# A change to a kernel

A Trainium2 kernel in Tile. Each change is traced through the code before it is run; then its result is given, and at the end why.

## The inputs

From the reference program:

~~~python
D_MODEL = 2048
BATCH = 1
SEQ = 1024
DEPTH = 1
DEC_BATCH = 8
DEC_SEQ = 8
PAST_LEN = 8192
PAGE_SIZE = 128
C_CONV = D_MODEL // 4
CONV_K = 31
DN_HEAD_DIM = 128
DN_HEADS = D_MODEL // 256
DN_WIDTH = DN_HEADS * DN_HEAD_DIM
DN_CONV_K = 4
DN_CHUNK = 64
MEM_HEADS = 4
MEM_HEAD_DIM = D_MODEL // 16
MEM_WIDTH = MEM_HEADS * MEM_HEAD_DIM
MEM_TOKENS = 256
MIX_WIDTH = C_CONV + DN_WIDTH + MEM_WIDTH
IN_SPLIT_SIZES = (C_CONV, C_CONV, C_CONV, 3 * DN_WIDTH, DN_WIDTH, DN_HEADS, DN_HEADS, MEM_WIDTH, MEM_WIDTH)
N_IN = 3 * C_CONV + 4 * DN_WIDTH + 2 * DN_HEADS + 2 * MEM_WIDTH
DEEPNORM_ALPHA = (2 * DEPTH) ** 0.25
DEEPNORM_BETA = (8 * DEPTH) ** -0.25
LN_EPS = 1e-5
NORM_EPS = 1e-6
kernel_name = "hymba_conformer_gdn_memory_step"
_first_inputs = setup_inputs
_narrow_inputs = setup_inputs
~~~

The reference program's inputs, by name, type and shape:

~~~text
x_prompt: float32 [1, 1024, 2048]
x_sample: float32 [8, 8, 2048]
mem_prompt: float32 [1, 256, 2048]
state_conv: float32 [1, 8, 30, 512]
state_qkv_conv: float32 [1, 8, 3, 3072]
state_delta: float32 [1, 8, 8, 128, 128]
cache_mem_k: float32 [1, 8, 256, 4, 128]
cache_mem_v: float32 [1, 8, 256, 4, 128]
w_in: float32 [1, 2048, 6672]
conv_w: float32 [1, 31, 512]
conv_b: float32 [1, 512]
conv_ln_g: float32 [1, 512]
conv_ln_b: float32 [1, 512]
qkv_conv_w: float32 [1, 4, 3072]
a_log: float32 [1, 8]
dt_bias: float32 [1, 8]
delta_norm_w: float32 [1, 128]
w_mem_k: float32 [1, 2048, 512]
w_mem_v: float32 [1, 2048, 512]
w_out: float32 [1, 2048, 2048]
ln_g: float32 [1, 2048]
ln_b: float32 [1, 2048]
~~~

## The kernel

This version passes the check below. Parts that the changes do not touch are left out, as marked.

~~~python
from collections import deque
from contextlib import ExitStack
import concourse.bass as bass
import concourse.tile as tile
from concourse import mybir
from concourse._compat import with_exitstack
F32 = mybir.dt.float32
F32R = mybir.dt.float32r
AF = mybir.ActivationFunctionType
ALU = mybir.AluOpType
AX = mybir.AxisListType
PSUM = bass.MemoryType.PSUM
DRAM = bass.MemoryType.DRAM
P = 128
KT = 16
NH = 8
DEPTH = 1
ALPHA = (2 * DEPTH) ** 0.25
LN_EPS = 1e-5
NORM_EPS = 1e-6
WB = 4
KEEP = 1
NSPLIT = 4 * 2 * 52 + 32 + 8 * KT
QSCALE = 128 ** -0.5
NTOK = (576, 512)
BANKS = (((0, 288), (288, 288)), ((0, 512),))
COL_GLU_A, COL_GLU_B, COL_CGATE = 0, 4, 8
COL_Q, COL_K, COL_V, COL_DGATE = 12, 20, 28, 36
COL_MQ, COL_MGATE = 44, 48
def ct_order():
    order = []
    for h in range(NH):
        order += [COL_K + h, COL_Q + h, COL_V + h, COL_DGATE + h]
    for j in range(4):
        order += [COL_GLU_A + j, COL_GLU_B + j]
    order += [COL_MQ + j for j in range(4)]
    order += [COL_MGATE + j for j in range(4)]
    order += [COL_CGATE + j for j in range(4)]
    return order
class Model:
    def __init__(self):
        self.clk = dict(PE=0.0, ACT=0.0, DVE=0.0, POOL=0.0, SP=0.0, DMA=0.0)
        self.rt = {}
    @staticmethod
    def key(x):
        return getattr(x, "tensor", x).name
    def ready(self, tiles):
        return max([self.rt.get(self.key(t), 0.0) for t in tiles], default=0.0)
    def run(self, eng, cost, out, ins):
        t = max(self.clk[eng], self.ready(ins))
        end = t + cost
        self.clk[eng] = end
        for o in out:
            k = self.key(o)
            self.rt[k] = max(self.rt.get(k, 0.0), end + 170)
def _free(x):
    n = 1
    for d in x.shape[1:]:
        n *= d
    return n
class Proxy:
    def __init__(self, model, name, eng):
        self._m, self._n, self._e = model, name, eng
# ... lines 64 to 96 left out
    def __init__(self, model):
        self.q = []
        self.m = model
    def add(self, g):
        self.q.append([g, ()])
# ... lines 102 to 126 left out
    def drain(self, cond):
        idle = 0
        while cond():
            if self.tick() == 0:
                self.m.clk["PE"] += 200
                idle += 1
                if idle > 5000:
                    raise RuntimeError("side work stuck")
@with_exitstack
def hybrid_step(ctx, tc, I, O):
    nc = tc.nc
    md = Model()
    act, dve, pool, pe, sp = (
        Proxy(md, n, e)
        for n, e in (("ACT", nc.scalar), ("DVE", nc.vector), ("POOL", nc.gpsimd), ("PE", nc.tensor), ("SP", nc.sync))
    )
    xp = ctx.enter_context(tc.tile_pool(name="xp", bufs=1))
    rawp = ctx.enter_context(tc.tile_pool(name="rawp", bufs=5))
    wp = ctx.enter_context(tc.tile_pool(name="wp", bufs=WB))
    psm = ctx.enter_context(tc.tile_pool(name="psm", bufs=4, space=PSUM))
    pss = ctx.enter_context(tc.tile_pool(name="pss", bufs=4, space=PSUM))
    drp = ctx.enter_context(tc.tile_pool(name="drp", bufs=1, space=DRAM))
    sctx = ExitStack()
    cst = sctx.enter_context(tc.tile_pool(name="cst", bufs=1))
    wk = sctx.enter_context(tc.tile_pool(name="wk", bufs=1))
# ... lines 152 to 154 left out
    def nm(s):
        uid[0] += 1
        return f"{s}{uid[0]}"
    wfree = [NW]
    fleet = []
    def W(shape, dt=F32, name="w", held=False):
        if not held:
            wfree[0] -= 1
            assert wfree[0] >= 0, name
        return wk.tile(shape, dt, tag="W", bufs=NW, name=nm(name))
    def T5(shape, dt=F32, name="t"):
        return wk.tile(shape, dt, tag="T5", bufs=N5, name=nm(name))
    def Z(shape, name="z"):
        return wk.tile(shape, F32, tag="Z", bufs=NZ, name=nm(name))
    tfree = [N5 + 4]
    def fr5(n):
        tfree[0] += n
    def room5(n, u):
        while tfree[0] < n + (0 if fleet[0] is u else KEEP):
            yield "B"
        tfree[0] -= n
    def fr(n=1):
        wfree[0] += n
    def room(n, last=None):
        while wfree[0] < n + (0 if last is None or last() else KEEP):
            yield "B"
        wfree[0] -= n
    live = [0]
    freed = [0.0] * 4
    def getps(name="ps"):
        while live[0] >= 4 or min(freed) > md.clk["PE"]:
            yield "B"
        freed.remove(min(freed))
        live[0] += 1
        return pss.tile([P, 512], F32, tag="s", name=nm(name))
    def getps2():
        while live[0] > 2 or sorted(freed)[1] > md.clk["PE"]:
            yield "B"
        out = []
        for _ in range(2):
            out.append((yield from getps()))
        return out
    def relps(n=1):
        live[0] -= n
        freed.extend([max(md.clk["ACT"], md.clk["DVE"]) + 100] * n)
    side = Side(md)
    def need(n=1):
        side.drain(lambda: wfree[0] < n)
    mixd = [drp.tile([KT, P, 1152 - 128 * p], F32, name=f"mx{p}") for p in range(2)]
    written = set()
    order = ct_order()
    def wsrc(ap):
        f = ap.rearrange("p k c -> p (k c)")
        return [("w", f[:, 0:1024], 1024), ("w", f[:, 1024:2048], 1024)]
# ... lines 209 to 230 left out
    XW = 8
    def load_more():
        while nload[0] < len(seq):
# ... lines 234 to 253 left out
            t = rawp.tile([P, 1024], F32, tag="raw", name=nm("raw"))
# ... lines 255 to 262 left out
    def take_x(kind):
        for i, (k, t) in enumerate(loaded):
            if k == kind:
                del loaded[i]
                return t
        raise RuntimeError("x not loaded")
    def done_raw(*last, cnt=outst):
        cnt[0] -= 1
        if cnt is xout:
            fr()
        md.clk["SP"] = max(md.clk["SP"], md.ready(last))
        load_more()
    Y = {}
# ... lines 276 to 278 left out
    def split_quarter():
        if cur[0] is None:
            if not loaded or loaded[0][0] != "w":
                return False
            cur[0] = loaded.popleft()[1]
            cur[1] = 0
# ... lines 285 to 287 left out
        if j < 0 or 8 <= j < 12:
            hi, lo = (wp.tile([P, 512], F32R, tag=x, bufs=WB, name=nm(x)) for x in ("wh", "wl"))
        elif j < 8:
            if j % 2 == 0:
                Y["held"] = Y["p"].tile([P, 2048], F32R, tag="y", bufs=8, name=nm("held"))
            hi, lo = (Y["held"][:, 1024 * (j % 2) + o:1024 * (j % 2) + o + 512] for o in (0, 512))
        else:
            assert nload[0] == len(seq)
            t = rawp.tile([P, 1024], F32R, tag="raw", name=nm("held"))
            hi, lo = t[:, 0:512], t[:, 512:1024]
        act.copy(out=hi, in_=s)
        dve.tensor_tensor(out=lo, in0=s, in1=hi.bitcast(F32), op=ALU.subtract)
        ready.append((hi, lo))
# ... lines 301 to 305 left out
    def ensure(n):
        while len(ready) < n:
            if not split_quarter():
                return
    def cvec(name, shape, src):
        t = cst.tile(shape, F32, name=name)
        sp.dma_start(out=t, in_=src)
        return t
# ... lines 314 to 321 left out
    wbr = cst.tile([P, KT, 32], F32, name="wbr")
    nc.vector.memset(wbr, 0.0)
    ident = cst.tile([P, P], F32, name="ident")
    ones = cst.tile([P, P], F32, name="ones")
    triu = cst.tile([P, P], F32, name="triu")
    tril = cst.tile([P, P], F32, name="tril")
    trilr = cst.tile([P, P], F32R, name="trilr")
    bl8r = cst.tile([P, P], F32R, name="bl8r")
    identr = cst.tile([P, P], F32R, name="identr")
    negr = cst.tile([P, P], F32R, name="negr")
    bu8 = cst.tile([P, P], F32, name="bu8")
    auq = cst.tile([P, P], F32, name="auq")
    LV = (1, 2, 4)
    mlev = {s: cst.tile([P, P], F32, name=f"mlev{s}") for s in LV}
    kab = cst.tile([P, 8], F32, name="kab")
    sgb = cst.tile([P, 8], F32, name="sgb")
    bm4 = cst.tile([P, 4], F32, name="bm4")
    cpm = cst.tile([P, 2], F32, name="cpm")
    kam = cst.tile([P, 1], F32, name="kam")
    sel16 = cst.tile([P, 16], F32, name="sel16")
    x0 = cst.tile([P, 4, 32], F32, name="x0")
    ubuf = [cst.tile([P, 4, P], F32, name=f"ubuf{i}") for i in range(3)]
    rbuf = [cst.tile([64, 4, 64], F32, name=f"rbuf{i}") for i in range(2)]
    powc = cst.tile([P, 8], F32, name="powc")
    nc.gpsimd.memset(ones, 1.0)
    nc.gpsimd.memset(powc[:, 0:4], -0.5)
    nc.gpsimd.memset(powc[:, 4:8], 0.5)
    def sel(out, in_, base, pattern, cm, fill=0.0):
        pool.affine_select(out=out, in_=in_, compare_op=ALU.is_ge, fill=fill, base=base, pattern=pattern,
                           channel_multiplier=cm)
    sel(triu, ones, 0, [[1, P]], -1)
    sel(tril, ones, -1, [[-1, P]], 1)
    sel(ident, triu, 0, [[-1, P]], 1)
    act.copy(out=trilr, in_=tril)
    pool.tensor_copy(out=identr, in_=ident)
    pool.tensor_scalar(out=negr, in0=tril, scalar1=-30000.0, scalar2=0.0, op0=ALU.mult, op1=ALU.add)
    def bat(x):
        return x.rearrange("p (b a t) -> p b a t", a=2, t=8)
    bl8 = W([P, P], name="bl8")
    for a in range(2):
        bu, bw = bat(bu8)[:, :, a, :], bat(bl8)[:, :, a, :]
        sel(bu, bat(ones)[:, :, a, :], 0, [[-16, 8], [0, 8]], 1)
        sel(bu, bu, 0, [[16, 8], [1, 8]], -1)
        sel(bw, bat(ones)[:, :, a, :], -1, [[-16, 8], [-1, 8]], 1)
        sel(bw, bw, 7, [[16, 8], [0, 8]], -1)
    pool.tensor_copy(out=auq, in_=bu8)
    nc.gpsimd.memset(bat(auq)[:, :, 0, :], 0.0)
    pool.tensor_copy(out=bl8r, in_=bl8)
    sel(kab, ones[:, 0:8], 0, [[-16, 8]], 1)
    sel(sgb, kab, 15, [[16, 8]], -1)
    sel(kab, kab, 7, [[16, 8]], -1)
    pool.tensor_tensor(out=sgb, in0=sgb, in1=kab, op=ALU.subtract)
    pool.tensor_tensor(out=sgb, in0=sgb, in1=kab, op=ALU.subtract)
    pool.tensor_tensor(out=bm4, in0=kab[:, 0:4], in1=kab[:, 4:8], op=ALU.add)
    for s in LV:
        nc.gpsimd.memset(mlev[s], 0.0)
        v = mlev[s].rearrange("p (b a u h v) -> p b a u h v", b=8, a=2, h=2, v=s)[:, :, 0, :, 1, :]
        for i in range(4 // s):
            sel(v[:, :, i], bat(ones)[:, :, 0, 0:s], -2 * s * i, [[-16, 8], [0, s]], 1)
            sel(v[:, :, i], v[:, :, i], 2 * s * i + s - 1, [[16, 8], [0, s]], -1)
    xqs = []
    for q in range(4):
        xq = W([P, 32, 16], name="xq")
        nc.gpsimd.memset(xq, 1.0)
        sel(xq, xq, -q, [[1, 32], [32, 16]], -4)
        sel(xq, xq, q, [[-1, 32], [-32, 16]], 4)
        xqs.append(xq)
    dgq = cst.tile([P, 320], F32, name="dgq")
    def skew(x, w):
        y = x.rearrange("p (r x) -> p r x", x=w)[:, :, 0:128]
        return y.rearrange("p r (g y) -> p r g y", y=32)[:, :, :, 0:8]
    for t in ubuf + rbuf + [dgq]:
        nc.gpsimd.memset(t, 0.0)
    nunit = [0]
    mbfree = [1]
    nea = cst.tile([P, NH], F32, name="nea")
    qctx = cst.tile([P, 24, 3], F32, name="qctx")
    qpo = cst.tile([P, 24, 3], F32, name="qpo")
    uctx = cst.tile([P, 4, 30], F32, name="uctx")
    mkd = drp.tile([2, P, 512], F32, name="mkd")
    mem = {}
    Sst = [None] * NH
    def bc(m, n=4):
        return m.unsqueeze(1).to_broadcast([m.shape[0], n, m.shape[1]])
    def bl(z, n, w):
        return z.unsqueeze(2).to_broadcast([z.shape[0], n, w])
    gates = [None, None]
    def gen_gates(p, psl):
        nt = NTOK[p]
        yield from room(1)
        e = W([P, nt], name="bdT", held=True)
        for (o, n), ps in zip(BANKS[p], psl):
            act.copy(out=e[:, o:o + n], in_=ps[:, 0:n])
        lhs = [e[:, 128 * c:128 * c + 128] for c in range(4)]
        if p == 0:
            es = T5([P, P], name="bds")
            src = psl[1][:, 224:288].rearrange("p (b t) -> p b t", t=8).unsqueeze(2).to_broadcast([P, 8, 2, 8])
            act.copy(out=bat(es), in_=src)
            lhs.append(es)
        relps(len(psl))
# ... lines 422 to 425 left out
        fr()
        yield from room(2)
        g0 = W([P, 5, 16], name="g0", held=True)
        if p == 1:
            nc.gpsimd.memset(g0[:, 4, :], 0.0)
        dve.tensor_copy(out=g0[:, 0:len(lhs), :], in_=pst[:, 0:16 * len(lhs)].rearrange("p (c n) -> p c n", n=16))
        relps()
        GT = cst.tile([P, 6, 40], F32, name=f"GT{p}")
        def G(i):
            return GT[:, i, :].rearrange("p (c h) -> p c h", h=NH)
# ... lines 436 to 456 left out
        gh = cst.tile([P, 40], F32R, name=f"gh{p}")
        gl = cst.tile([P, 40], F32, name=f"gl{p}")
        gf = GT[:, 1, :]
        act.copy(out=gh, in_=gf)
        dve.tensor_tensor(out=gl, in0=gf, in1=gh.bitcast(F32), op=ALU.subtract)
        if p == 0:
            gx = T5([P, 8, 8], name="gx")
            dve.tensor_tensor(out=gx, in0=bl(GT[:, 1, 32:40], 8, 8), in1=bc(kab, 8), op=ALU.mult)
        yield (GT, gl) + ((gx,) if p == 0 else ())
        ps = yield from getps()
# ... lines 467 to 474 left out
        if p == 0:
            egs = cst.tile([P, 8, 8], F32, name="egs")
            cs = cst.tile([P, 2, NH], F32, name="cs")
# ... lines 478 to 491 left out
    def transposes(ps, src, n=4, rows=P, cols=P):
        for c in range(n):
            pe.transpose(out=ps[0:cols, c * rows:(c + 1) * rows], in_=src[:, c * cols:(c + 1) * cols],
                         identity=ident[0:rows, 0:rows])
    def rscale(out, srcs, scales):
        for c, (x, s) in enumerate(zip(srcs, scales)):
            act.activation(out=out[:, c, :], in_=x, func=AF.Identity, scale=s)
    def g3(ps, n=4, w=P):
        return ps[:, 0:n * w].rearrange("p (c n) -> p c n", c=n)
    def put_mixed(p, k, m):
        yield (m,)
        yield from room(1)
        hi = W([P, NTOK[p]], F32R, name="mxh", held=True)
        act.copy(out=hi, in_=m)
        parts = (hi, m.bitcast(F32R))
        dve.tensor_tensor(out=parts[1], in0=m, in1=hi.bitcast(F32), op=ALU.subtract)
# ... lines 508 to 514 left out
    def evac_qkv(p, ci, psl):
        xr = wk.tile([P, 603], F32, tag="X", bufs=NX, name=nm("xr"))
        xs = xr[:, 515:603].rearrange("p (b t) -> p b t", t=11)
        if p == 0:
            nc.gpsimd.memset(xr[:, 0:3], 0.0)
            act.copy(out=xr[:, 3:291], in_=psl[0][:, 0:288])
            act.copy(out=xr[:, 291:515], in_=psl[1][:, 0:224])
            act.copy(out=xs[:, :, 3:11], in_=psl[1][:, 224:288].rearrange("p (b t) -> p b t", t=8))
            pool.tensor_copy(out=xs[:, :, 0:3], in_=scx[:, ci, :].rearrange("p (b t) -> p b t", t=3))
            pool.tensor_copy(out=qctx[:, ci, :], in_=xr[:, 512:515])
            pool.tensor_copy(out=scx[:, ci, :].rearrange("p (b t) -> p b t", t=3), in_=xs[:, :, 8:11])
        else:
            pool.tensor_copy(out=xr[:, 0:3], in_=qctx[:, ci, :])
            act.copy(out=xr[:, 3:515], in_=psl[0])
            pool.tensor_copy(out=qpo[:, ci, :], in_=xr[:, 512:515])
        return xr, xs
    def gen_conv4(p, ci, xr, xs, u, key):
        yield from room(1, lambda: fleet[0] is u)
        acc = W([P, NTOK[p]], name="cv", held=True)
        dve.tensor_scalar(out=acc[:, 0:512], in0=xr[:, 0:512], scalar1=qcw[:, ci, 0:1], scalar2=None, op0=ALU.mult)
# ... lines 535 to 553 left out
    def gen_k(u):
        p, h = u["p"], u["h"]
        while gates[p] is None or "ok_k" not in u:
            yield "B"
        gt = gates[p]
        u["gt"] = gt
        yield from room(2, lambda: fleet[0] is u)
        gmh = W([P, 4, P], F32R, name="gmh", held=True)
        gml = W([P, 4, P], F32R, name="gml", held=True)
# ... lines 563 to 565 left out
        yield (kT,)
        yield from room(1, lambda: fleet[0] is u)
        psK = yield from getps()
        transposes(psK, kT)
# ... lines 570 to 573 left out
        for c in range(4):
            jk = T5([P, P], name="jk")
            act.activation(out=jk, in_=psK[:, c * P:(c + 1) * P], func=AF.Square, accum_out=ss[:, c:c + 1])
        dve.tensor_tensor(out=kd, in0=g3(psK), in1=bl(gt["ed"][:, 0:4, h], 4, P), op=ALU.mult)
        relps()
        u["kd"] = kd
        yield (gmh, gml)
        psD = yield from getps()
        pe.matmul(out=psD.rearrange("p (c n) -> p c n", c=4), lhsT=identr, rhs=bc(negr), start=True, stop=False)
        pe.matmul(out=psD, lhsT=trilr, rhs=gmh.rearrange("p a b -> p (a b)"), start=False, stop=False)
        pe.matmul(out=psD, lhsT=trilr, rhs=gml.rearrange("p a b -> p (a b)"), start=False, stop=True)
        fr()
        D = W([P, 4, P], name="D", held=True)
        act.activation(out=D, in_=g3(psD), func=AF.Exp)
        relps()
        yield (z,)
# ... lines 590 to 595 left out
        yield
        yield from room(1, lambda: fleet[0] is u)
        psKK = yield from getps()
        for c in range(4):
# ... lines 600 to 604 left out
        yield (Dz,)
        yield from room(1, lambda: fleet[0] is u)
        Y = W([P, 4, P], name="Y", held=True)
        dve.tensor_tensor(out=Y, in0=g3(psKK), in1=Dz, op=ALU.mult)
        fr()
        relps()
        n = nunit[0]
        nunit[0] += 1
        ysc = drp.tile([4, 4, 32, 32], F32, tag="ysc", bufs=3, name=nm("ysc"))
        xsc = drp.tile([4, 4, 32, 32], F32, tag="xsc", bufs=3, name=nm("xsc"))
        yield (Y,)
        for b in range(4):
            sl = slice(32 * b, 32 * b + 32)
            sp.dma_start(out=ysc[:, b].rearrange("c j i -> j c i"), in_=Y[sl, :, sl])
        while mbfree[0] == 0:
            yield "B"
        mbfree[0] -= 1
        mb = wk.tile([P, 32, 32], F32, tag="MB", bufs=1, name=nm("mb"))
        for g in range(8):
            sp.dma_start(out=mb[g:P:8], in_=ysc.rearrange("c b j i -> (c b) j i"))
        yield from room5(3, u)
        X = T5([P, 4, 32], name="X")
        pool.tensor_copy(out=X, in_=x0)
        yield (mb,)
        nc.vector.memset(mb.rearrange("p j i -> p (j i)")[:, 0:1024:33], 1.0)
        tmp = T5([P, 4, 32], name="xt")
        for i in range(1, 32):
            dve.tensor_tensor(out=tmp[:, :, 0:i + 1], in0=bc(mb[:, 0:i + 1, i]), in1=X[:, :, 0:i + 1], op=ALU.mult)
            yield "R"
            dve.tensor_reduce(out=X[:, :, i], in_=tmp[:, :, 0:i + 1], axis=AX.X, op=ALU.add)
            yield "R"
        mbfree[0] += 1
        yield (X,)
        sp.dma_start(out=xsc.rearrange("c b (g q) i -> (c b g) (q i)", g=8), in_=X.rearrange("p q i -> p (q i)"))
        Uc = T5([P, 4, 32], name="Uc")
        sp.dma_start(out=Uc, in_=xsc.rearrange("c b j i -> (b j) c i"))
        yield (Uc,)
        Rc = T5([P, 4, 32], name="Rc")
        dve.transpose(out=Rc, in_=Uc)
        U = ubuf[n % 3]
        R = rbuf[n % 2]
        for b in range(4):
            sl = slice(32 * b, 32 * b + 32)
            act.copy(out=U[sl, :, sl], in_=Uc[sl])
        for b in range(2):
            sl = slice(32 * b, 32 * b + 32)
            act.copy(out=R[sl, :, sl], in_=Rc[sl])
        u["U"] = U
        yield (Uc, Rc)
        ps = yield from getps()
        for c in range(4):
            for q in range(2):
                e, o = 64 * q, 64 * q + 32
                pe.matmul(out=ps[o:o + 32, 32 * c:32 * c + 32], lhsT=Y[e:e + 32, c, o:o + 32], rhs=Rc[e:e + 32, c],
                          start=True, stop=True)
        Pc = T5([P, 4, 32], name="Pc")
        for o in (32, 96):
            act.copy(out=Pc[o:o + 32], in_=ps[o:o + 32, 0:P].rearrange("p (c n) -> p c n", c=4))
        relps()
        yield (Pc,)
        ps = yield from getps()
        for c in range(4):
            for q in range(2):
                e, o = 64 * q, 64 * q + 32
                pe.matmul(out=ps[e:e + 32, 32 * c:32 * c + 32], lhsT=Pc[o:o + 32, c], rhs=Uc[o:o + 32, c], start=True,
                          stop=True)
            pe.matmul(out=ps[32:64, 32 * c:32 * c + 32], lhsT=Uc[32:64, c], rhs=Pc[32:64, c], start=True, stop=True)
        fr5(3)
        dve.tensor_copy(out=R[32:64, :, 0:32], in_=ps[32:64, 0:P].rearrange("p (c n) -> p c n", c=4))
        for q in range(2):
            e, o = 64 * q, 64 * q + 32
            dve.tensor_copy(out=U[e:e + 32, :, o:o + 32], in_=ps[e:e + 32, 0:P].rearrange("p (c n) -> p c n", c=4))
        relps()
        yield (U, R)
        yield from room(1, lambda: fleet[0] is u)
        ps = yield from getps()
        for c in range(4):
            pe.matmul(out=ps[64:128, 64 * c:64 * c + 64], lhsT=Y[0:64, c, 64:128], rhs=R[:, c], start=True, stop=True)
        P6 = W([P, 4, 64], name="P6", held=True)
        act.copy(out=P6[64:128], in_=ps[64:128, 0:256].rearrange("p (c n) -> p c n", c=4))
        yield (P6,)
        for c in range(4):
            pe.matmul(out=ps[0:64, 256 + 64 * c:320 + 64 * c], lhsT=P6[64:128, c], rhs=U[64:128, c, 64:128],
                      start=True, stop=True)
        fr(2)
        dve.tensor_copy(out=U[0:64, :, 64:128], in_=ps[0:64, 256:512].rearrange("p (c n) -> p c n", c=4))
        relps()
        u["ok_U"] = True
    def gen_q(u):
        p, h = u["p"], u["h"]
        while "ok_q" not in u or "Dm" not in u:
            yield "B"
        qT, kT = u["qT"], u["kT"]
        yield (qT, kT, u["Dm"])
        yield from room(1, lambda: fleet[0] is u)
        psA = yield from getps()
        for c in range(4):
            pe.matmul(out=psA[:, c * P:(c + 1) * P], lhsT=kT[:, c * P:(c + 1) * P], rhs=qT[:, c * P:(c + 1) * P],
                      start=True, stop=True)
        A = W([P, 4, P], name="A", held=True)
        dve.tensor_tensor(out=A, in0=g3(psA), in1=u["Dm"], op=ALU.mult)
        fr()
        relps()
        u["A"] = A
        yield
        pq = yield from getps()
        transposes(pq, qT)
        cq = Z([P, 4], name="cq")
        for c in range(4):
            jk = T5([P, P], name="jk")
            act.activation(out=jk, in_=pq[:, c * P:(c + 1) * P], func=AF.Square, accum_out=cq[:, c:c + 1])
        relps()
        yield (cq,)
        dve.tensor_scalar(out=cq, in0=cq, scalar1=NORM_EPS, scalar2=NORM_EPS * P, op0=ALU.add, op1=ALU.mult)
        u["cq"] = cq
        u["ok_A"] = True
    def gen_v(u):
        while "ok_v" not in u or "sg" not in u:
            yield "B"
        yield (u["vT"],)
        psV = yield from getps()
        transposes(psV, u["vT"])
        vs = W([P, 4, P], name="vs", held=True)
        for c in range(4):
            act.activation(out=vs[:, c, :], in_=psV[:, c * P:(c + 1) * P], func=AF.Identity, scale=u["sg"][:, c:c + 1])
        relps()
        u["vs"] = vs
        u["ok_V"] = True
    def gen_chain(u):
# ... lines 734 to 736 left out
        gt = u["gt"]
        yield from room(1, lambda: fleet[0] is u)
        yield from room5(3, u)
        ot = W([P, 4, P], name="ot", held=True)
        yield (u["U"], u["A"], u["vs"], u["kd"])
        for c in range(4):
            cs = slice(c * P, (c + 1) * P)
            S = Sst[h]
            neg, eg = gt["neg"][:, c, h:h + 1], gt["eg"][:, c, h:h + 1]
            if S is None:
                r = u["vs"][:, c, :]
            else:
                psA = yield from getps()
                pe.matmul(out=psA[:, 0:P], lhsT=u["kT"][:, cs], rhs=S, start=True, stop=True)
                pe.matmul(out=psA[:, P:2 * P], lhsT=u["qT"][:, cs], rhs=S, start=True, stop=True)
                r = T5([P, P], name="r")
                dve.scalar_tensor_tensor(out=r, in0=psA[:, 0:P], scalar=neg, in1=u["vs"][:, c, :], op0=ALU.mult,
                                         op1=ALU.add)
                oi = T5([P, P], name="oi")
                act.activation(out=oi, in_=psA[:, P:2 * P], func=AF.Identity, scale=eg)
                relps()
                yield (r,)
            psW = yield from getps()
            pe.matmul(out=psW[:, 0:P], lhsT=u["U"][:, c, :], rhs=r, start=True, stop=True)
            ut = T5([P, P], name="ut")
            act.activation(out=ut, in_=psW[:, 0:P], func=AF.Identity, scale=u["B"][:, c:c + 1])
            relps()
# ... lines 764 to 767 left out
            Sn = wk.tile([P, P], F32, tag="S", bufs=NH + 2, name=nm("S"))
            if S is None:
                dve.tensor_copy(out=Sn, in_=psS[:, 0:P])
                dve.tensor_copy(out=ot[:, c, :], in_=psS[:, P:2 * P])
# ... lines 772 to 778 left out
        fr(5)
        fr5(3)
        if p == 1:
            sp.dma_start(out=O["delta_p"][h], in_=Sst[h])
        z = Z([P, 8], name="oz")
        for c in range(4):
            jk = T5([P, P], name="jk")
            act.activation(out=jk, in_=ot[:, c, :], func=AF.Square, accum_out=z[:, c:c + 1])
        yield (z,)
# ... lines 788 to 801 left out
        if p == 0:
            while "osT" not in u:
                yield "B"
            dve.tensor_tensor(out=m[:, 512:576], in0=u["osT"], in1=u["sgate"][:, 512:576], op=ALU.mult)
            fr5(1)
        fr()
        yield from put_mixed(p, 4 + h, m)
        inflight[0] -= 1
        fleet.remove(u)
    def gen_s(u):
        h = u["h"]
        while not ("ok_k" in u and "ok_q" in u and "ok_v" in u) or gates[0] is None:
            yield "B"
        gt = gates[0]
        kq, vx = u["kq"], u["vx"]
        S0 = []
        yield from room(3, lambda: fleet[0] is u)
        for i in range(2):
            t = W([P, 4, P], name="S0", held=True)
            sp.dma_start(out=t, in_=I["sdelta"][h][:, 4 * i:4 * i + 4, :])
            S0.append(t)
        yield from room5(8, u)
        gmh, gml = (T5([P, P], F32R, name=n) for n in ("gmsh", "gmsl"))
        pool.tensor_scalar(out=gmh, in0=bu8, scalar1=gt["gh"][:, 4, h:h + 1].bitcast(F32), scalar2=0.0, op0=ALU.mult,
                           op1=ALU.add)
        pool.tensor_scalar(out=gml, in0=bu8, scalar1=gt["gl"][:, 4, h:h + 1], scalar2=0.0, op0=ALU.mult, op1=ALU.add)
        yield (kq, vx)
        ps = yield from getps()
        pe.transpose(out=ps[:, 0:128], in_=kq, identity=ident)
        pe.transpose(out=ps[:, 128:256], in_=vx, identity=ident)
        z = Z([P, 8], name="sz")
        sq = T5([P, P], name="sqs")
        act.activation(out=sq, in_=ps[:, 0:128], func=AF.Square, accum_out=z[:, 0:1])
        kd = T5([P, P], name="kds")
        dve.tensor_scalar(out=kd, in0=ps[:, 0:128], scalar1=gt["ed"][:, 4, h:h + 1], scalar2=None, op0=ALU.mult)
        dve.tensor_scalar(out=z[:, 0:1], in0=z[:, 0:1], scalar1=NORM_EPS, scalar2=None, op0=ALU.add)
# ... lines 838 to 841 left out
        dve.tensor_scalar(out=cq, in0=z[:, 0:1], scalar1=NORM_EPS * P, scalar2=None, op0=ALU.mult)
        vs = T5([P, P], name="vss")
        dve.tensor_scalar(out=vs, in0=ps[:, 128:256], scalar1=z[:, 3:4], scalar2=None, op0=ALU.mult)
        relps()
        yield (gmh, gml)
        ps = yield from getps()
        pe.matmul(out=ps[:, 0:128], lhsT=bl8r, rhs=gmh, start=True, stop=False)
        pe.matmul(out=ps[:, 0:128], lhsT=bl8r, rhs=gml, start=False, stop=True)
        pe.matmul(out=ps[:, 128:256], lhsT=kq, rhs=kq, start=True, stop=True)
        D = T5([P, P], name="Ds")
        act.activation(out=D, in_=ps[:, 0:128], func=AF.Exp)
        Y, A = T5([P, P], name="Ys"), T5([P, P], name="As")
# ... lines 854 to 857 left out
        U, R = T5([P, P], name="Us"), T5([P, P], name="Rs")
# ... lines 859 to 861 left out
        ps = yield from getps()
        pe.transpose(out=ps[:, 0:128], in_=U, identity=ident)
        dve.tensor_copy(out=R, in_=ps[:, 0:128])
        relps()
        Yl, Pl = T5([P, P], name="Yl"), T5([P, P], name="Pl")
        for s in (2, 4):
            dve.tensor_tensor(out=Yl, in0=Y, in1=mlev[s], op=ALU.mult)
# ... lines 869 to 879 left out
            relps()
        fr5(3)
        yield tuple(S0)
        ps = yield from getps()
        for g in range(4):
            pe.matmul(out=ps[32 * g:32 * g + 32, 0:256], lhsT=kq[:, 32 * g:32 * g + 32],
                      rhs=S0[g // 2][:, 2 * (g % 2):2 * (g % 2) + 2, :].rearrange("p b v -> p (b v)"), start=True,
                      stop=True)
        fr5(2)
        r = T5([P, P], name="rs")
        dve.scalar_tensor_tensor(out=r, in0=ps[:, 0:128], scalar=gt["cs"][:, 0, h:h + 1], in1=vs, op0=ALU.mult,
                                 op1=ALU.add)
# ... lines 892 to 895 left out
        ps = yield from getps()
        pe.matmul(out=ps[:, 0:128], lhsT=U, rhs=r, start=True, stop=True)
        ut = T5([P, P], name="uts")
        dve.tensor_scalar(out=ut, in0=ps[:, 0:128], scalar1=B, scalar2=None, op0=ALU.mult)
        for i in range(2):
            rscale(S0[i], [S0[i][:, b, :] for b in range(4)], [gt["egs"][:, h, 4 * i + b:4 * i + b + 1] for b in range(4)])
        yield (ut,)
        pe.matmul(out=ps[:, 128:256], lhsT=A, rhs=ut, start=True, stop=True)
        o = T5([P, P], name="os")
        dve.tensor_tensor(out=o, in0=r, in1=ps[:, 128:256], op=ALU.add)
        relps()
        ux = W([P, 4, P], name="ux", held=True)
        rscale(ux, [ut] * 4, [bm4[:, r:r + 1] for r in range(4)])
        sq2 = T5([P, P], name="sqs")
        act.activation(out=sq2, in_=o, func=AF.Square, accum_out=z[:, 5:6])
        dve.scalar_tensor_tensor(out=z[:, 5:6], in0=z[:, 5:6], scalar=1.0 / P, in1=cq, op0=ALU.mult, op1=ALU.add)
        pool.tensor_tensor(out=z[:, 6:7], in0=z[:, 5:6], in1=powc[:, 0:1], op=ALU.pow)
        dve.tensor_scalar(out=o, in0=o, scalar1=z[:, 6:7], scalar2=None, op0=ALU.mult)
        yield (ux,)
        psl = yield from getps2()
        for v in range(0, 4, 2):
            for i in range(2):
                rows = slice(64 * i, 64 * i + 64)
                pe.matmul(out=psl[i][:, 128 * v:128 * v + 256], lhsT=kd[rows],
                          rhs=ux[rows, v:v + 2, :].rearrange("p a b -> p (a b)"), start=True, stop=True)
        for i in range(2):
            dve.tensor_tensor(out=S0[i], in0=S0[i], in1=g3(psl[i]), op=ALU.add)
        relps(2)
        fr()
# ... lines 925 to 929 left out
        ps = yield from getps()
        pe.transpose(out=ps[:, 0:128], in_=o, identity=ident)
        osT = T5([P, 8, 8], name="osT")
        act.activation(out=osT, in_=bat(ps[:, 0:128])[:, :, 1, :], func=AF.Identity, scale=dnw)
        relps()
# ... lines 935 to 938 left out
    def gen_cgroup(p, j, a_sb, sg, psl):
        st = convst[p]
        nt = NTOK[p]
        for (o, n), ps in zip(BANKS[p], psl):
# ... lines 943 to 950 left out
        u = wk.tile([P, 846], F32, tag="U", bufs=NU, name=nm("u"))
# ... lines 952 to 998 left out
    def lnsum(p, s):
        out = []
        for (o, n) in BANKS[p]:
            ps = yield from getps()
            pe.matmul(out=ps[:, 0:n], lhsT=ones, rhs=s[:, o:o + n], start=True, stop=True)
            out.append(ps)
        return out
# ... lines 1006 to 1040 left out
        for (o, n), ps in zip(BANKS[p], psl):
# ... lines 1042 to 1073 left out
    def gen_att(p, h, mq):
# ... lines 1075 to 1079 left out
        PT = [W([P, 4, P], name="PT", held=True) for _ in range(2)]
# ... lines 1081 to 1102 left out
        ps = yield from getps()
# ... lines 1104 to 1107 left out
        act.copy(out=om[:, 0:512], in_=ps)
# ... lines 1109 to 1161 left out
    def split_x(k, src, n):
        t = xp.tile([P, 1152], F32R, tag=f"x{k}", name=nm("x"))
        xh[k], xl[k] = t[:, 0:n], t[:, 576:576 + n]
        act.copy(out=xh[k], in_=src)
        dve.tensor_tensor(out=xl[k], in0=src, in1=xh[k].bitcast(F32), op=ALU.subtract)
    def load_mixed(p, k):
        assert (p, k) in written
        t = xp.tile([P, 1152], F32R, tag=f"x{k}", name=nm("x"))
        xfull[k], xh[k], xl[k] = t[:, 1024:1152], t[:, 0:512], t[:, 512:1024]
        n = 1152 - 128 * p
        sp.dma_start(out=t[:, 0:n].bitcast(F32), in_=mixd[p][k])
    def mm3(out, wh, wl, k, sl, first, last):
        pe.matmul(out=out, lhsT=wh, rhs=xh[k][:, sl], start=first, stop=False)
        pe.matmul(out=out, lhsT=wh, rhs=xl[k][:, sl], start=False, stop=False)
        pe.matmul(out=out, lhsT=wl, rhs=xh[k][:, sl], start=False, stop=last)
# ... lines 1177 to 1183 left out
        def gate(c0, st_set):
            need()
            s = W([P, nt], name="sgate")
            for (o, n), ps in zip(BANKS[p], psl):
                act.activation(out=s[:, o:o + n], in_=ps[:, 0:n], func=AF.Silu)
            st_set(s)
# ... lines 1190 to 1240 left out
    def gemm(p, t, prev_fin, xhook=None):
        psl = [None] * len(BANKS[p])
        for q in range(4):
# ... lines 1244 to 1246 left out
            for bi, (o, n) in enumerate(BANKS[p]):
                if psl[bi] is None:
                    psl[bi] = psm.tile([P, 512], F32, tag="m", name=nm("m"))
# ... lines 1250 to 1263 left out
    def bd_group(out, k0, xs):
        for i, x in enumerate(xs):
            pe.matmul(out=out[32 * i:32 * i + 32, 0:x.shape[1]], lhsT=wbr[:, k0 + i, :], rhs=x, start=(k0 == 0),
                      stop=(k0 + 4 == KT))
    psbd = [next_ps for next_ps in (pss.tile([P, 512], F32, tag="s", name=nm("bd")) for _ in range(2))]
    live[0] += 2
    del freed[:2]
    ps0 = [psm.tile([P, 512], F32, tag="m", name=nm("m")) for _ in range(2)]
# ... lines 1272 to 1301 left out
    def load_mem():
        r = take_x("KV")
        need(4)
        for i in range(2):
            src = r[:, 512 * i:512 * i + 512]
            mh = W([P, 512], F32R, name="mh")
            ml = W([P, 512], F32R, name="ml")
            act.copy(out=mh, in_=src)
            dve.tensor_tensor(out=ml, in0=src, in1=mh.bitcast(F32), op=ALU.subtract)
            mhl.append([t.rearrange("p (k t) -> p k t", k=2) for t in (mh, ml)])
        done_raw(mh, ml)
    def run_mem(prev_fin):
# ... lines 1314 to 1316 left out
        bank = [(pss if i > 1 else psm).tile([P, 512], F32, tag="mmss"[i], name=nm("mm")) for i in range(4)]
# ... lines 1318 to 1368 left out
    def reload_mem():
        need(4)
        mkT = [W([P, 2, 256], name="mkT") for _ in range(2)]
        mvs = [W([P, 512], name="mvs") for _ in range(2)]
        for i in range(2):
            sp.dma_start(out=mkT[i].rearrange("p c n -> p (c n)"), in_=mkd[i])
            sp.dma_start(out=mvs[i], in_=O["mem_v"][i * P:(i + 1) * P])
        mem["kT", 1], mem["v", 1] = mkT, mvs
# ... lines 1377 to 1391 left out
    def prefetch_b(q):
        need(2)
        for k in (2 * q, 2 * q + 1):
            early.append(W([P, 512], name="xw"))
            sp.dma_start(out=early[k], in_=I["xb"][:, k, :])
    def refill_m(q):
        for k in range(4 * q, 4 * q + 4):
            load_mixed(0, k)
    pb = []
    for t in range(1, 52):
# ... lines 1402 to 1404 left out
        if t == 51:
            side.drain(lambda: live[0] > 3)
            pb.append(pss.tile([P, 512], F32, tag="s", name=nm("bd")))
# ... lines 1408 to 1420 left out
    def open_out():
        side.drain(lambda: side.q)
        sctx.close()
        yp = ctx.enter_context(tc.tile_pool(name="yp", bufs=1))
        Y["p"] = yp
        Y["g"], Y["b"] = (yp.tile([P, 2048], F32, name=n) for n in ("lng", "lnb"))
        for k in "gb":
            sp.dma_start(out=Y[k], in_=I["ln" + k].partition_broadcast(P))
        Y["eps"] = yp.tile([P, 1], F32, name="epsc")
        i0 = yp.tile([P, 64], F32, name="i0")
        Y["id"] = yp.tile([P, 64], F32R, name="idr")
# ... lines 1432 to 1436 left out
    def load_xt(g, cb, i, o, rows):
        cs = slice(cb * 512, cb * 512 + 512)
        t = Y["p"].tile([P, 512], F32, tag="xt", bufs=6, name=nm("xt"))
        sp.dma_start(out=t[0:rows], in_=I["xs"][:, cs] if rows == 64 else I["xp"][g * 512 + o:g * 512 + o + P, cs])
        return t
    def residual(rows, cb, y, bst, t, b):
        ycb = y[0:rows, cb * 512:cb * 512 + 512]
        dve.scalar_tensor_tensor(out=ycb, in0=t[0:rows], scalar=ALPHA, in1=b[0:rows], op0=ALU.mult, op1=ALU.add)
        return bst[0:rows, cb, :], ycb
    def gen_sample(cb, y, bst, t, b):
        z = Y["p"].tile([P, 512], F32R, tag="zs", bufs=1, name=nm("zs"))
        act.copy(out=z[64:128], in_=b[64:128])
        yield (z,)
        b2 = psm.tile([P, 512], F32, tag="m", name=nm("om"))
        pe.matmul(out=b2[0:64], lhsT=Y["id"][64:128], rhs=z[64:128], start=True, stop=True)
        yield (b2,)
        st = residual(64, cb, y, bst, t, b)
        dve.tensor_tensor(out=st[1], in0=st[1], in1=b2[0:64], op=ALU.add)
        yield from gen_ln(64, cb, st, y, bst, O["y_s"])
    def ln_stats(rows, bst):
        mv = Y["p"].tile([P, 2], F32, tag="mv", bufs=6, name=nm("mv"))
        rs = Y["p"].tile([P, 2], F32, tag="rs", bufs=6, name=nm("rs"))
        r, nmr, mean = rs[0:rows, 0:1], rs[0:rows, 1:2], mv[0:rows, 0:1]
        dve.bn_aggr(out=mv[0:rows], in_=bst[0:rows])
        yield (mv,)
        act.activation(out=r, in_=mv[0:rows, 1:2], func=AF.Sqrt, bias=Y["eps"][0:rows])
        yield (rs,)
        dve.reciprocal(out=r, in_=r)
        dve.scalar_tensor_tensor(out=nmr, in0=mean, scalar=-1.0, in1=r, op0=ALU.mult, op1=ALU.mult)
        return r, nmr, mean
# ... lines 1467 to 1485 left out
    def finish_out(y, bst, xt, bank):
        o, src = residual(P, 3, y, bst, xt, bank)
        dve.bn_stats(out=o, in_=src)
        mv = Y["p"].tile([P, 2], F32, tag="mv", bufs=6, name=nm("mv"))
        rs = Y["p"].tile([P, 2], F32, tag="rs", bufs=6, name=nm("rs"))
# ... lines 1491 to 1494 left out
        def center(c):
            yc, gc = (t[:, c[0]:c[1]] for t in (y, Y["g"]))
            dve.scalar_tensor_tensor(out=yc, in0=yc, scalar=mean, in1=gc, op0=ALU.subtract, op1=ALU.mult)
        def store(c):
            sp.dma_start(out=O["y_p"][512 + 3 * P:512 + 4 * P, c[0]:c[1]], in_=y[:, c[0]:c[1]])
# ... lines 1500 to 1519 left out
    for g in range(2):
        tiles = [(i * P, P) for i in range(4)] + ([(512, 64)] if g == 0 else [])
        ys, bst = [None] * 5, [None] * 5
        for cb in range(4):
# ... lines 1524 to 1528 left out
            for i in idx:
                tag = ("mmmss" if nblk == 0 else "mmsss")[i]
                bank[i] = (psm if tag == "m" else pss).tile([P, 512], F32, tag=tag, name=nm("om"))
            def out3(i, k, wh, wl):
                b, (o, rows) = bank[i], tiles[i]
                if rows == 64:
                    pe.matmul(out=b, lhsT=xfull[k], rhs=wh, start=(k == 0), stop=False)
                    pe.matmul(out=b, lhsT=xfull[k], rhs=wl, start=False, stop=(k == KT - 1))
                    return
                sl = slice(o, o + rows)
                pe.matmul(out=b, lhsT=xh[k][:, sl], rhs=wh, start=(k == 0), stop=False)
                pe.matmul(out=b, lhsT=xl[k][:, sl], rhs=wh, start=False, stop=False)
                pe.matmul(out=b, lhsT=xh[k][:, sl], rhs=wl, start=False, stop=(k == KT - 1))
            def done(i):
                o, rows = tiles[i]
                if cb == 0:
                    ys[i] = Y["p"].tile([P, 2048], F32, tag="y", bufs=8, name=nm("y"))
                    bst[i] = Y["p"].tile([P, 4, 6], F32, tag="bst", bufs=10, name=nm("bst"))
                if rows == 64:
                    side.add(gen_sample(cb, ys[i], bst[i], xt[i], bank[i]))
                    return
                st = residual(rows, cb, ys[i], bst[i], xt[i], bank[i])
                side.add(gen_ln(P, cb, st, ys[i], bst[i], O["y_p"][g * 512 + o:g * 512 + o + P, :]))
# ... lines 1552 to 1583 left out
_OUTS = {
# ... lines 1585 to 1592 left out
    def chan(x):
        return x.T.reshape(16, 128, -1).transpose(1, 0, 2)
# ... lines 1595 to 1638 left out
def kernel(**inputs):
    import concourse.bacc as _bacc
    from concourse.bass_utils import run_bass_kernel_spmd as _run
    arrays = {f"in_{k}_dram": v for k, v in layout(inputs).items()}
    nc = _bacc.Bacc("TRN2", target_bir_lowering=False, num_devices=1)
    I = {k[3:-5]: nc.dram_tensor(k, v.shape, mybir.dt.from_np(v.dtype), kind="ExternalInput").ap()
         for k, v in arrays.items()}
    O = {k: nc.dram_tensor(f"out_{k}_dram", s, F32, kind="ExternalOutput").ap() for k, s in _OUTS.items()}
    with tile.TileContext(nc) as tc:
        hybrid_step(tc, I, O)
    r = _run(nc, [arrays], core_ids=[0])
    return unlayout({k: r.results[0][f"out_{k}_dram"] for k in _OUTS})
~~~

## The check

Each version is built for the chip and then run in the instruction-level simulator with its race detector on. The run must end, and the outputs must be finite and agree with the reference within bounds. A version can fail by a data race, a semaphore race, a deadlock, NaN or inf, wrong values, a read of memory that it has not written, or a refusal by the build. The simulator fills memory that was never written with NaN and refuses most reads of bytes that still belong to an earlier tile. Tile gives a tile its slot at its first write; tiles of one tag take their slots in the order in which the code first writes them, while other ready work may be reordered; a deadlock over slots is found when the kernel is built.

## Change 1, to the kernel above

~~~diff
--- before.py
+++ after.py
@@ -341,7 +341,6 @@
     sel16 = cst.tile([P, 16], F32, name="sel16")
     x0 = cst.tile([P, 4, 32], F32, name="x0")
     ubuf = [cst.tile([P, 4, P], F32, name=f"ubuf{i}") for i in range(3)]
-    rbuf = [cst.tile([64, 4, 64], F32, name=f"rbuf{i}") for i in range(2)]
     powc = cst.tile([P, 8], F32, name="powc")
     nc.gpsimd.memset(ones, 1.0)
     nc.gpsimd.memset(powc[:, 0:4], -0.5)
@@ -390,7 +389,7 @@
     def skew(x, w):
         y = x.rearrange("p (r x) -> p r x", x=w)[:, :, 0:128]
         return y.rearrange("p r (g y) -> p r g y", y=32)[:, :, :, 0:8]
-    for t in ubuf + rbuf + [dgq]:
+    for t in ubuf + [dgq]:
         nc.gpsimd.memset(t, 0.0)
     nunit = [0]
     mbfree = [1]
@@ -642,52 +641,46 @@
         Rc = T5([P, 4, 32], name="Rc")
         dve.transpose(out=Rc, in_=Uc)
         U = ubuf[n % 3]
-        R = rbuf[n % 2]
+        for e, o in ((0, 32), (64, 96)):
+            nc.gpsimd.memset(U[e:e + 32, :, o:o + 32], 0.0)
         for b in range(4):
             sl = slice(32 * b, 32 * b + 32)
             act.copy(out=U[sl, :, sl], in_=Uc[sl])
-        for b in range(2):
-            sl = slice(32 * b, 32 * b + 32)
-            act.copy(out=R[sl, :, sl], in_=Rc[sl])
         u["U"] = U
-        yield (Uc, Rc)
-        ps = yield from getps()
+        yield (U, Rc)
+        yield from room(1, lambda: fleet[0] is u)
+        pa, pb = yield from getps2()
+        ya, yb = (g3(x[:, 128:384], 4, 64) for x in (pa, pb))
         for c in range(4):
-            for q in range(2):
-                e, o = 64 * q, 64 * q + 32
-                pe.matmul(out=ps[o:o + 32, 32 * c:32 * c + 32], lhsT=Y[e:e + 32, c, o:o + 32], rhs=Rc[e:e + 32, c],
+            for e, o in ((0, 32), (64, 96)):
+                pe.matmul(out=pa[o:o + 32, 32 * c:32 * c + 32], lhsT=Y[e:e + 32, c, o:o + 32], rhs=Rc[e:e + 32, c],
                           start=True, stop=True)
-        Pc = T5([P, 4, 32], name="Pc")
+            pe.matmul(out=yb[32:64, c], lhsT=Rc[32:64, c], rhs=Y[32:64, c, 64:128], start=True, stop=True)
+            for o in (64, 96):
+                pe.matmul(out=yb[o:o + 32, c, 32:64], lhsT=Y[32:64, c, o:o + 32], rhs=Rc[32:64, c], start=True,
+                          stop=True)
+        P6 = W([P, 4, 64], name="P6", held=True)
         for o in (32, 96):
-            act.copy(out=Pc[o:o + 32], in_=ps[o:o + 32, 0:P].rearrange("p (c n) -> p c n", c=4))
-        relps()
-        yield (Pc,)
-        ps = yield from getps()
+            act.copy(out=Rc[o:o + 32], in_=g3(pa, 4, 32)[o:o + 32])
+        act.copy(out=Y[32:64, :, 64:128], in_=yb[32:64])
+        act.copy(out=P6[64:128, :, 32:64], in_=yb[64:128, :, 32:64])
+        yield (Rc, Y)
         for c in range(4):
-            for q in range(2):
-                e, o = 64 * q, 64 * q + 32
-                pe.matmul(out=ps[e:e + 32, 32 * c:32 * c + 32], lhsT=Pc[o:o + 32, c], rhs=Uc[o:o + 32, c], start=True,
-                          stop=True)
-            pe.matmul(out=ps[32:64, 32 * c:32 * c + 32], lhsT=Uc[32:64, c], rhs=Pc[32:64, c], start=True, stop=True)
+            for o in (64, 96):
+                pe.matmul(out=ya[o:o + 32, c, 0:32], lhsT=Y[0:64, c, o:o + 32], rhs=Rc[0:64, c], start=True, stop=True)
+            for e, o in ((64, 96), (0, 32)):
+                pe.matmul(out=pb[e:e + 32, 32 * c:32 * c + 32], lhsT=Rc[e:e + 64, c], rhs=U[e:e + 64, c, o:o + 32],
+                          start=True, stop=True)
         fr5(3)
-        dve.tensor_copy(out=R[32:64, :, 0:32], in_=ps[32:64, 0:P].rearrange("p (c n) -> p c n", c=4))
-        for q in range(2):
-            e, o = 64 * q, 64 * q + 32
-            dve.tensor_copy(out=U[e:e + 32, :, o:o + 32], in_=ps[e:e + 32, 0:P].rearrange("p (c n) -> p c n", c=4))
-        relps()
-        yield (U, R)
-        yield from room(1, lambda: fleet[0] is u)
-        ps = yield from getps()
+        act.copy(out=P6[64:128, :, 0:32], in_=ya[64:128, :, 0:32])
+        for e in (64, 0):
+            dve.tensor_copy(out=U[e:e + 32, :, e + 32:e + 64], in_=g3(pb, 4, 32)[e:e + 32])
+        relps()
+        yield (U, P6)
         for c in range(4):
-            pe.matmul(out=ps[64:128, 64 * c:64 * c + 64], lhsT=Y[0:64, c, 64:128], rhs=R[:, c], start=True, stop=True)
-        P6 = W([P, 4, 64], name="P6", held=True)
-        act.copy(out=P6[64:128], in_=ps[64:128, 0:256].rearrange("p (c n) -> p c n", c=4))
-        yield (P6,)
-        for c in range(4):
-            pe.matmul(out=ps[0:64, 256 + 64 * c:320 + 64 * c], lhsT=P6[64:128, c], rhs=U[64:128, c, 64:128],
-                      start=True, stop=True)
+            pe.matmul(out=ya[0:64, c], lhsT=P6[64:128, c], rhs=U[64:128, c, 64:128], start=True, stop=True)
         fr(2)
-        dve.tensor_copy(out=U[0:64, :, 64:128], in_=ps[0:64, 256:512].rearrange("p (c n) -> p c n", c=4))
+        dve.tensor_copy(out=U[0:64, :, 64:128], in_=ya[0:64])
         relps()
         u["ok_U"] = True
     def gen_q(u):
~~~

### Trace

1. The hunks in order.
 - Declarations: `rbuf` (two `[64, 4, 64]` cst tiles) goes, and the initial memset loop covers `ubuf + [dgq]`.
 - `gen_k` after `dve.transpose`: a new `nc.gpsimd.memset` of `U[e:e+32, :, o:o+32]` for (0,32) and (64,96). The `R` copies go.
 - `yield (U, Rc)`, then `room(1)` for W before `getps2()`. `pa` and `pb` are two tag "s" banks; `ya`, `yb` are their columns 128:384 seen as `[P, 4, 64]`.
 - First matmul group: `pa[32:64]`, `pa[96:128]`, `yb[32:64]`, `yb[64:128]`. Copies into `Rc`, `Y`, `P6`. `Pc` goes.
 - Second group: `ya[64:128, c, 0:32]` and `pb[0:32]`, `pb[64:96]`. `fr5(3)`, copies into `P6` and `U`, `relps()`.
 - Third group: `ya[0:64, c]`, `fr(2)`, copy to `U[0:64, :, 64:128]`, `relps()`.

2. Removed names. `rbuf` and `R` were read only by the removed lines of `gen_k` among the printed ones; `gen_s` makes its own `R` from T5. cst shrinks. `Pc` has no printed reader left. `pb` is assigned inside `gen_k`, so it is local there and does not disturb the outer `pb = []`. Closed.

3. Old algebra. Write blocks 0..3 of 32, U_k for the diagonal blocks, R_k = U_k transposed (`dve.transpose` works on 32x32 blocks). The old code formed U_eo = U_e Y_eo U_o inside each pair, then P6 = Y_AB^T U_AA^T, then U_AB = P6^T U_BB. The new code must give the same.

4. First group, c = 0. `pa[32:64, 0:32]` = Y01^T R0, `pa[96:128, 0:32]` = Y23^T R2. `yb[32:64, 0]` = R1^T Y_1B = U1 Y_1B, 32 x 64. `yb[64:96, 0, 32:64]` = Y12^T R1, `yb[96:128, 0, 32:64]` = Y13^T R1. The transpose of U_AA has a zero block at row 0, column 1, so columns 32:64 of P6 are exactly Y_1B^T R1. The copy to `P6[64:128, :, 32:64]` is right. At c = 3 the `pa` columns are 96:128 and the `ya`/`yb` columns are 320:384, inside the 512.

5. Second group. Is `Y[0:64, c, o:o+32]` still usable after `act.copy(out=Y[32:64, :, 64:128], in_=yb[32:64])`? It now holds Y_0o on rows 0:32 and U1 Y_1o on rows 32:64. `Rc[0:64]` holds R0 and Y01^T R0. The product is Y_0o^T R0 + Y_1o^T U1^T Y01^T R0. Old `R[32:64, :, 0:32]` was U1^T Y01^T R0, so this is column block 0 of P6. Equal.

6. `pb[e]` = `Rc[e:e+64]`^T `U[e:e+64, c, o:o+32]`. For e = 0: R0^T times `U[0:32, 32:64]` plus (Y01^T R0)^T U1. The first term must vanish. `U = ubuf[n % 3]`, so from n = 3 that block would hold an older U01; the new memset zeroes it on each unit, and the result is copied back only after the matmul. For e = 64 the same holds with `U[64:96, 96:128]`. The sum is U0 Y01 U1 and U2 Y23 U3. The DVE copies write `U[0:32, :, 32:64]` and `U[64:96, :, 96:128]`, the intended blocks.

7. Third group: `P6[64:128, c]` with `U[64:128, c, 64:128]`. Rows 96:128, columns 64:96 are zero from the startup memset and are written by nothing printed; the other three blocks are written by step 6 and the diagonal copies. P6 columns 0:32 and 32:64 are both written on partitions 64:128. Result U_AA Y_AB U_BB. Closed.

8. Are overwrites ordered? `Rc[32:64]` is overwritten after three kinds of matmul read it, and `Y[32:64, :, 64:128]` after two. These are accesses to tiles, for which the dependence tracking inserts write-after-read waits. Y's DMA reads into `ysc` touch only the diagonal blocks and precede these in the code. The pool memset of `U` comes, in the code, where the ACT writes of `U` already stood, so an earlier unit's readers are ordered the same way. `yield (U, Rc)` only paces emission.

9. Never-written reads. `pa` rows 32:64 and 96:128 of columns 0:128, `yb[32:64]` in full, `yb[64:128, :, 32:64]`, `ya[64:128, :, 0:32]`, `ya[0:64]` in full, `pb` rows 0:32 and 64:96 of columns 0:128: each has a matmul for every c. None reads `ya[64:128, :, 32:64]` or `yb[64:128, :, 0:32]`, the unwritten halves. All matmuls have `start=True, stop=True`, so cleared bits destroy no open sum; the Trainium skill's PSUM page says the clear touches bits and not data.

10. Row tiles in one bank. The Trainium skill's PSUM page warns that unordered TensorE writes from different row tiles of one tiling mode into one bank and quadrant collide, and quotes AWS more broadly for one bank. First group: `pa` takes row tile 0 into quadrant 1 and row tile 64 into quadrant 3, different quadrants. Every `yb` write comes from rows 32:64, a single row tile.
 Second group: all `ya` writes use rows 0:64; `pb` takes rows 64:128 into quadrant 2 and rows 0:64 into quadrant 0, again apart.

11. Between groups: `pb` quadrant 2 is written by row tile 32, then by row tile 64. Can they overlap? The second write follows `act.copy(out=P6[64:128, :, 32:64], in_=yb[64:128, :, 32:64])`, a read of that same bank by another engine, which is serialized against both. `pa` quadrant 3 is likewise split by the `Rc` copy, and the third group's `ya[0:64]` by the `P6` copy. No same-quadrant overlap remains. The broader quoted wording is met by neither the old pair (row tiles 0 and 64, quadrants 1 and 3), which ran, nor the new; the measured rule is per quadrant.

12. Operand legality. Every lhsT/rhs pair shares start partition and height: 32/32, 0/64, 64/64, 0/32, 64/32. Outputs start at 0, 32, 64, 96 with M of 32 or 64. ACT and DVE copies from start 32 or 96 span 32 partitions, from 64 at most 64. The pool memset touches SBUF only. `P6`, `Rc` and `Y` are F32. Closed.

13. Tokens. `getps2` waits for `live[0] <= 2` before taking both, so it never holds one while waiting for another. Two `relps()` follow: balanced. W: `room(1)` then `P6`, and `fr(2)` for `Y` and `P6`, as before. `fr5(3)` occurs once.

14. New ordering: `room(1)` is now awaited while the 3 T5 tokens are held; earlier `fr5(3)` came first. `gen_chain` takes `room(1)` and then `room5(3)`, so a cycle is conceivable: a non-leader holding T5 waits for W, while the leader holding W waits for T5. `KEEP` leaves the leader one W, not three T5. It needs T5 nearly used up by units parked here. N5, NW and the fleet limit are in unprinted lines, so this stays open. T5 slots themselves ease: `Pc` is gone and only `Rc` stays live across the wait.

15. Weighing. Values, written bytes, banks and operand rules close. The riskiest new access is the K = 64 read of `U[e:e+64, c, o:o+32]`, closed by the `nc.gpsimd.memset(U[e:e + 32, :, o:o + 32], 0.0)` line. The one residue is the token order of step 14, a possible build-time stall with no printed line that makes it certain. The forecast is a pass.

Verdict before the run: it passes the check (chance of passing: 84 in 100).

### Result

The version passed the check.

## Why change 1 passed

A near version failed with a data race:

~~~text
PsumBankConflict: PSUM bank conflict (core 0): PE WRITE(ps290_1942) and the earlier PE WRITE(ps290_1942) both use PSUM bank 7, partitions 32-63, and nothing orders them: the earlier instruction is PE instruction #922 and engine PE is only synchronized with PE instructions through #884. PSUM collision: two Tensor Engine matmuls from different row tiles (stationary operands at SBUF partitions 0 and 32, tiling mode 32x32) write the same PSUM bank quadrant (partitions 32-63 and 32-63) without ordering. The PE array runs different row tiles of one tiling mode concurrently; on trn2 this is NRT error 1004 (PSUM_COLLISION) at 4 or more fp32 columns per matmul and silently wrong sums at 1-2 columns.
[cut]
~~~

From that version to this one:

~~~diff
--- before.py
+++ after.py
@@ -642,41 +642,44 @@
         dve.transpose(out=Rc, in_=Uc)
         U = ubuf[n % 3]
+        for e, o in ((0, 32), (64, 96)):
+            nc.gpsimd.memset(U[e:e + 32, :, o:o + 32], 0.0)
         for b in range(4):
             sl = slice(32 * b, 32 * b + 32)
             act.copy(out=U[sl, :, sl], in_=Uc[sl])
         u["U"] = U
-        yield (Uc, Rc)
+        yield (U, Rc)
         yield from room(1, lambda: fleet[0] is u)
-        ps = yield from getps()
+        pa, pb = yield from getps2()
+        ya, yb = (g3(x[:, 128:384], 4, 64) for x in (pa, pb))
         for c in range(4):
-            x = 128 + 64 * c
             for e, o in ((0, 32), (64, 96)):
-                pe.matmul(out=ps[o:o + 32, 32 * c:32 * c + 32], lhsT=Y[e:e + 32, c, o:o + 32], rhs=Rc[e:e + 32, c],
+                pe.matmul(out=pa[o:o + 32, 32 * c:32 * c + 32], lhsT=Y[e:e + 32, c, o:o + 32], rhs=Rc[e:e + 32, c],
                           start=True, stop=True)
-            pe.matmul(out=ps[32:64, x:x + 64], lhsT=Rc[32:64, c], rhs=Y[32:64, c, 64:128], start=True, stop=True)
-            for e in (0, 32):
-                pe.matmul(out=ps[64:128, x + e:x + e + 32], lhsT=Y[e:e + 32, c, 64:128], rhs=Rc[e:e + 32, c],
-                          start=True, stop=(e == 32))
-        Pc = W([P, 384], name="Pc", held=True)
-        act.copy(out=Pc[32:64], in_=ps[32:64, 0:384])
-        act.copy(out=Pc[96:128, 0:P], in_=ps[96:128, 0:P])
-        yield (Pc,)
+            pe.matmul(out=yb[32:64, c], lhsT=Rc[32:64, c], rhs=Y[32:64, c, 64:128], start=True, stop=True)
+            for o in (64, 96):
+                pe.matmul(out=yb[o:o + 32, c, 32:64], lhsT=Y[32:64, c, o:o + 32], rhs=Rc[32:64, c], start=True,
+                          stop=True)
+        P6 = W([P, 4, 64], name="P6", held=True)
+        for o in (32, 96):
+            act.copy(out=Rc[o:o + 32], in_=g3(pa, 4, 32)[o:o + 32])
+        act.copy(out=Y[32:64, :, 64:128], in_=yb[32:64])
+        act.copy(out=P6[64:128, :, 32:64], in_=yb[64:128, :, 32:64])
+        yield (Rc, Y)
         for c in range(4):
-            x, v = 128 + 64 * c, 384 + 32 * c
-            pe.matmul(out=ps[64:128, x:x + 32], lhsT=Pc[32:64, x:x + 64], rhs=Pc[32:64, 32 * c:32 * c + 32],
-                      start=False, stop=True)
-            for e, o in ((0, 32), (64, 96)):
-                pe.matmul(out=ps[e:e + 32, v:v + 32], lhsT=Pc[o:o + 32, 32 * c:32 * c + 32], rhs=Uc[o:o + 32, c],
+            for o in (64, 96):
+                pe.matmul(out=ya[o:o + 32, c, 0:32], lhsT=Y[0:64, c, o:o + 32], rhs=Rc[0:64, c], start=True, stop=True)
+            for e, o in ((64, 96), (0, 32)):
+                pe.matmul(out=pb[e:e + 32, 32 * c:32 * c + 32], lhsT=Rc[e:e + 64, c], rhs=U[e:e + 64, c, o:o + 32],
                           start=True, stop=True)
         fr5(3)
-        act.copy(out=Pc[64:128, 128:384], in_=ps[64:128, 128:384])
-        for e, o in ((64, 96), (0, 32)):
-            dve.tensor_copy(out=U[e:e + 32, :, o:o + 32], in_=ps[e:e + 32, 384:512].rearrange("p (c n) -> p c n", c=4))
-        yield (U, Pc)
+        act.copy(out=P6[64:128, :, 0:32], in_=ya[64:128, :, 0:32])
+        for e in (64, 0):
+            dve.tensor_copy(out=U[e:e + 32, :, e + 32:e + 64], in_=g3(pb, 4, 32)[e:e + 32])
+        relps()
+        yield (U, P6)
         for c in range(4):
-            pe.matmul(out=ps[0:64, 128 + 64 * c:192 + 64 * c], lhsT=Pc[64:128, 128 + 64 * c:192 + 64 * c], rhs=U[64:128, c, 64:128],
-                      start=True, stop=True)
+            pe.matmul(out=ya[0:64, c], lhsT=P6[64:128, c], rhs=U[64:128, c, 64:128], start=True, stop=True)
         fr(2)
-        dve.tensor_copy(out=U[0:64, :, 64:128], in_=ps[0:64, 128:384].rearrange("p (c n) -> p c n", c=4))
+        dve.tensor_copy(out=U[0:64, :, 64:128], in_=ya[0:64])
         relps()
         u["ok_U"] = True
~~~

Most fragile is PSUM, since the first matmul group uses stationary operands starting at partitions 0, 32 and 64. The rule comes from the message and the Trainium skill's PSUM page: unordered TensorE writes from different row tiles of one tiling mode into one bank and quadrant collide.

The near version used a single `ps`. There `ps[o:o + 32, ...]` with `Y[0:32]` and `ps[32:64, x:x + 64]` with `Rc[32:64, c]` both write partitions 32-63. These are likely the named pair, matching row tiles 0 and 32 in mode 32x32.

This version takes `pa, pb = yield from getps2()`. The `pa` writes use row tiles 0 and 64 in quadrants 1 and 3; every first-group `yb` write, in bank `pb`, uses `Rc[32:64]` or `Y[32:64]`, a single row tile. Later groups reuse these banks, but the ACT copies from `pa` and `yb` separate them from the first writes, and the copy from `ya` precedes the third group.

The values also hold. The longer read `U[e:e + 64, c, o:o + 32]` would take in an older unit's off-diagonal block, but `nc.gpsimd.memset(U[e:e + 32, :, o:o + 32], 0.0)` clears it. `Rc` and `Y` are overwritten only after the first group's reads. The memset's necessity was not run.

On a chip. No chip run of this version is shown, and a pass in the simulator leaves that open.

The trace in hindsight. The forecast was right. Steps 10 and 11 decided it: they went through row tiles per bank and quadrant, within and between groups, and the near version's message confirms that this was the real hazard. Step 6 closed the stale block of `U`.

Step 8 is false in "after three kinds of matmul read it": two matmul statements read `Rc[32:64]` in the first group, the one into `yb[32:64, c]` and the one into `yb[o:o + 32, c, 32:64]`, giving three matmuls per `c`.

Step 14 rested on unprinted N5, NW and fleet limits; the pass settles that no stall over the tokens occurs in this build.

To carry over. When matmuls on different 32-row slices are merged into shared PSUM banks, list the stationary start partition, tiling mode and output quadrant of each write, and wherever different row tiles of one tiling mode meet in one bank and quadrant, require a separate bank or quadrant, or a wait or an explicit drain that orders them.
